# A change to a kernel

A Trainium2 kernel in Tile. Each change is traced through the code before it is run; then its result is given, and at the end why.

## The inputs

From the reference program:

~~~python
D_MODEL = 1024
BATCH = 1
SEQ = 256
DEPTH = 2
GRID_W = 64
Q_BLOCK = 128
HEAD_DIM = 64
ROPE_THETA = 10000.0
EPS = 1e-6
NEG_INF = -1e30
A_HEADS = 8
A_KV_HEADS = 2
B_HEADS = 8
B_BRANCHES = ((128, 1), (512, 4), (2048, 16))
NUM_BUCKETS = 32
REL_MAX_DISTANCE = 1024
C_HEADS = 16
C_Q_RANK = 256
C_KV_RANK = 128
C_NOPE_DIM = 64
C_ROPE_DIM = 32
C_V_DIM = 64
D_FF = 4 * D_MODEL
A_Q_W = A_HEADS * HEAD_DIM
A_KV_W = A_KV_HEADS * HEAD_DIM
B_W = B_HEADS * HEAD_DIM
AB_IN_W = A_Q_W + 2 * A_KV_W + 3 * B_W
AB_OUT_IN = A_Q_W + B_W
C_DOWN_W = C_Q_RANK + C_KV_RANK + C_ROPE_DIM
C_QK_DIM = C_NOPE_DIM + C_ROPE_DIM
C_OUT_IN = C_HEADS * C_V_DIM
N_EVEN = (DEPTH + 1) // 2
N_ODD = DEPTH // 2
N_EVEN_2 = (DEPTH + 1) // 2
N_ODD_2 = DEPTH // 2
MIX_WIDTH = D_MODEL
HALF = MIX_WIDTH // 2
ML_HEADS = 4
ML_HD = HALF // ML_HEADS
ML_CHUNK = 64
FOX_HEADS = 8
FOX_HD = HALF // FOX_HEADS
FOX_QBLOCK = 128
SSM_HEADDIM = 64
SSM_HEADS = HALF // SSM_HEADDIM
SSM_GROUPS = 2
SSM_CONV = 4
def setup_inputs(seed=0):
    out = dict(first_inputs(seed))
    for name, value in second_inputs(seed + 1).items():
        if name != "x":
            out[name + "_2"] = value
    return out
def setup_inputs(seed=0):
    import zlib
    import numpy as np
    out = dict(_drawn_inputs(seed))
    spreads = {}
    factors = {'norm_mix_g': 7.033,
     'a_q_norm_g': 8.0,
     'a_k_norm_g': 8.0,
     'c_q_norm_g': 8.0,
     'c_kv_norm_g': 8.0,
     'ev_ml_norm_2': 8.0,
     'od_conv_b_2': 8.0,
     'od_d_skip_2': 8.0,
     'od_ssm_norm_2': 8.0,
     'od_pool_b_2': 8.0,
     'od_pool_scale_2': 3.003,
     'ffn_conv_b_2': 6.512}
    for name, (base, spread) in spreads.items():
        noise = np.random.default_rng([zlib.crc32(name.encode()), seed]).standard_normal(out[name].shape)
        drawn = base * np.exp(spread * noise) if base else spread * noise
        out[name] = __import__('jax').numpy.asarray(drawn.astype(out[name].dtype))
    for name, factor in factors.items():
        out[name] = (out[name] * factor).astype(out[name].dtype)
    return out
~~~

## The kernel

This version passes the check below. Parts that the changes do not touch are left out, as marked.

~~~python
import math
from contextlib import ExitStack
import numpy as np
import concourse.bass as bass
import concourse.tile as tile
from concourse import mybir
from concourse._compat import with_exitstack
F32 = mybir.dt.float32
F32R = mybir.dt.float32r
AF = mybir.ActivationFunctionType
ALU = mybir.AluOpType
AX = mybir.AxisListType
P = 128
S = 256
D = 1024
KT = D // P
# ... lines 17 to 19 left out
RAWS = 3
# ... lines 21 to 25 left out
    return np.concatenate([np.arange(a, b) for a, b in spans])
def _mla_q_cols(pair):
    out = []
    for h in (2 * pair, 2 * pair + 1):
# ... lines 30 to 33 left out
        rope = [x1, x2, x2, x1]
        out += [nope, *rope] if h % 2 == 0 else [*rope, nope]
    return np.concatenate(out)
def weight_plan():
    plan = []
    def xs(name, idx, cols, kts=range(KT), nk=4):
# ... lines 40 to 56 left out
    def ffn(idx):
        cc = lambda t: _cols((128 * t, 128 * t + 128), (N_FF2 + 128 * t, N_FF2 + 128 * t + 128))
        xs("ffn_w_up_2", idx, np.concatenate([cc(0), cc(1)]))
        for i in range(1, 11):
            ws("ffn_w_up_2", idx, cc(2 * i))
            ws("ffn_w_up_2", idx, cc(2 * i + 1))
            if i >= 2:
                down("ffn_w_down_2", idx, [2 * (i - 2), 2 * (i - 2) + 1])
        for d in (9, 10):
            down("ffn_w_down_2", idx, [2 * d, 2 * d + 1])
# ... lines 67 to 96 left out
    xs("od_w_in_2", 0, np.arange(1544, 2056))
    down("od_w_out_2", 0, [4, 5, 6, 7, 0, 1, 2, 3])
    ffn(1)
    return plan
def lay_weights(inputs):
    parts, sizes = [], []
    src = {}
    def block(name, idx, kts, cols):
        key = (name, idx)
        if key not in src:
            w = np.asarray(inputs[name])[idx]
            src[key] = w.reshape(w.shape[0] // P, P, w.shape[1])
        w = src[key]
# ... lines 110 to 115 left out
    for name, idx, kts, cols in weight_plan():
        if "|" in name:
# ... lines 118 to 120 left out
            b = np.concatenate([block("c_w_uq", 0, [0, 1], qc), block("c_w_ukv", 0, [0], kn)], axis=1)
# ... lines 122 to 124 left out
        sizes.append(b.shape[1])
    return np.concatenate(parts), sizes
def shape_tables():
    f = np.float32
    t = {}
    def angles(pos, dim):
        inv = f(10000.0) ** (-np.arange(0, dim, 2, dtype=f) / f(dim))
        return pos.astype(f)[:, None] * inv[None, :].astype(f)
    def tok(a):
        return a.reshape(2, P, -1).transpose(1, 0, 2).reshape(P, -1).astype(f)
    row, col = np.repeat(np.arange(4), 64), np.tile(np.arange(64), 4)
    ang = np.concatenate([angles(row, 32), angles(col, 32)], axis=-1)
    c, s = np.cos(ang).astype(f), np.sin(ang).astype(f)
    t["rope_ax"] = np.concatenate([tok(np.concatenate([c, c], 1)), tok(np.concatenate([-s, s], 1))], axis=1)
    ang = angles(np.arange(S), 32)
    c, s = np.cos(ang).astype(f), np.sin(ang).astype(f)
    t["rope_k"] = np.concatenate([tok(np.concatenate([c, c], 1)), tok(np.concatenate([-s, s], 1))], axis=1)
    sc = f(96.0 ** -0.5)
    rope = np.concatenate([c.T, c.T, -s.T, s.T], 0) * sc
    ones = np.full((64, S), sc, f)
    t["rope_q"] = np.concatenate([np.concatenate([ones, rope], 0), np.concatenate([rope, ones], 0)], axis=1).astype(f)
    off = np.arange(-255, 256)
    n = np.abs(off)
    nf = np.maximum(n, 1).astype(f)
# ... lines 149 to 161 stand in the diff
    t["mask_s"] = np.concatenate([np.where(i[:, None] <= i[None, :], 0, NEG).astype(f), z], 1)
    pw = np.zeros((4, S, S), f)
    tt = np.arange(S)
    for g, w in enumerate((2, 4, 8, 16)):
        for a in range(S):
            lo = max(a + 1 - w, 0)
# ... lines 168 to 171 left out
    t["ident"] = np.eye(P, dtype=f)
    return {k: np.ascontiguousarray(v, dtype=f) for k, v in t.items()}
class Kern:
    def __init__(self, ctx, tc, a, sizes, stop=None):
# ... lines 176 to 178 left out
        self.wraw = pool("wraw", RAWS)
# ... lines 180 to 182 left out
        self.scrp = pool("scr", 1)
        self.gb = pool("gb", 2)
        self.tn = pool("tn", 24)
        psum = bass.MemoryType.PSUM
# ... lines 187 to 189 left out
        self.dram = pool("dram", 1, space=bass.MemoryType.DRAM)
        self.bg, self.bgcost, self.marks, self.deferred = [], 0.0, set(), []
        self.sizes = sizes
        self.off = np.concatenate([[0], np.cumsum([P * n for n in sizes])]).tolist()
        self.raw, self.w = {}, {}
        self.n_dma = self.n_split = self.n_free = 0
        self.freed = set()
        self.blocks = {}
        for i, (name, idx, *_) in enumerate(weight_plan()):
# ... lines 199 to 202 left out
    def ps(self, shape, kind="s"):
        pool = {"acc": self.p_acc, "s": self.p_s, "o": self.p_o}[kind]
        return pool.tile(shape, F32, tag=kind, name=kind)
    def scr(self, shape):
        return self.scrp.tile(shape, F32, tag="s4", name="s4", bufs=3)
    def scr2(self, shape):
        return self.scrp.tile(shape, F32, tag="s2", name="s2", bufs=5)
    def tiny(self, n):
        return self.tn.tile([P, n], F32, tag="tiny", name="tiny")
# ... lines 212 to 219 stand in the diff
                out=t[:, :n], in_=self.a["weights"][self.off[i]:self.off[i + 1]].rearrange("(p n) -> p n", p=P)
            )
            self.raw[i] = t
            self.n_dma += 1
    def split_step(self):
        i = self.n_split
        n = self.sizes[i]
# ... lines 227 to 231 left out
        raw = self.raw[i]
        a, b = self.part, min(self.part + SUB, n)
        self.nc.scalar.activation(out=hi[:, a:b], in_=raw[:, a:b], func=AF.Copy)
        self.nc.vector.tensor_tensor(out=lo[:, a:b], in0=raw[:, a:b], in1=hi[:, a:b].bitcast(F32), op=ALU.subtract)
        self.part = b
        if b == n:
            del self.raw[i]
            self.part = 0
            self.n_split += 1
            self.dmas()
    def can_split(self):
        return self.n_split < min(self.n_free + RING, len(self.sizes))
    def piece(self, name, nk):
        i = self.blocks[name].pop(0)
        while self.n_split <= i:
            assert self.can_split(), (name, i, self.n_free)
            self.split_step()
        n = self.sizes[i]
# ... lines 250 to 252 left out
    def free(self, *pieces):
        self.freed |= {p[0] for p in pieces}
        while self.n_free in self.freed:
            self.n_free += 1
    def tick(self, ns):
# ... lines 258 to 263 left out
        while self.bgcost > 0 and self.bg:
# ... lines 265 to 277 left out
    def later(self, ns):
        for e in self.deferred:
            e[0] -= ns
        while self.deferred and self.deferred[0][0] <= 0:
            self.deferred.pop(0)[1]()
    def defer(self, ns, fn):
        self.deferred.append([ns, fn])
    def flush(self):
        while self.deferred:
            self.deferred.pop(0)[1]()
    def wait(self, mark):
        while mark not in self.marks:
            yield None
    def need(self, *marks):
        for mark in marks:
            while mark not in self.marks:
# ... lines 294 to 297 left out
    def mm(self, out, lhsT, rhs, start=True, stop=True):
        self.nc.tensor.matmul(out, lhsT=lhsT, rhs=rhs, start=start, stop=stop)
    def tr(self, out, in_):
        self.nc.tensor.transpose(out, in_, self.ident)
    def mm3x(self, out, xh, xl, wh, wl, start, stop):
        self.mm(out, xh, wh, start, False)
        self.mm(out, xh, wl, False, False)
        self.mm(out, xl, wh, False, stop)
    def mm3w(self, out, xh, xl, wh, wl, start, stop):
        self.mm(out, wh, xh, start, False)
        self.mm(out, wh, xl, False, False)
        self.mm(out, wl, xh, False, stop)
    def split_from(self, hi, lo, src):
        self.nc.scalar.activation(out=hi, in_=src, func=AF.Copy)
        self.nc.vector.tensor_tensor(out=lo, in0=src, in1=hi.bitcast(F32), op=ALU.subtract)
    def xt_tile(self):
        t = self.xp.tile([P, 2, KT, S], F32R, tag="xt", name="xt")
        return t
    def unit_x(self, w, xt, ncols, npieces, post, mid=None, kind="acc"):
# ... lines 317 to 324 stand in the diff
                    pieces.append(self.piece(w, nk))
# ... lines 326 to 331 stand in the diff
                if h == 1:
                    self.free(pieces[j])
            post(h, acc)
    def unit_w(self, w, xt, post, kind="acc", nkt=KT):
        pc = self.piece(w, nkt)
        _, wh, wl = pc
        acc = self.ps([P, 2, S], kind)
        for j in range(2):
            for kt in range(nkt):
                self.mm3w(acc[:, j], xt[:, 0, kt], xt[:, 1, kt], wh[:, kt, j * P:j * P + P],
                          wl[:, kt, j * P:j * P + P], kt == 0, kt == nkt - 1)
                self.tick(3 * 109)
        self.free(pc)
        post(acc)
    def down_piece(self, acc, pc, x, h, start, stop, cs=(0, 1)):
        _, wh, wl = pc
# ... lines 348 to 354 left out
    def down_last(self, acc, pcs, xs, post, mid, start=False):
        n = len(pcs)
        for h in range(2):
            for c in range(2):
                for i in range(n):
                    if h == 1 and c == 1 and i == n - 1:
                        mid()
                    self.down_piece(acc, pcs[i], xs[i], h, start and i == 0, i == n - 1, (c,))
                post(h, c, acc[h][c])
# ... lines 364 to 383 stand in the diff
        return g
    def rms_part(self, h, g, dst):
        nc, res = self.nc, self.res
        ss = self.tiny(2)
        junk = self.scr2([P, 512])
        for c in range(2):
            nc.scalar.activation(out=junk, in_=res[:, h, c * 512:c * 512 + 512], func=AF.Square,
                                 accum_out=ss[:, c:c + 1])
        tot = self.tiny(1)
        nc.vector.tensor_tensor(out=tot, in0=ss[:, 0:1], in1=ss[:, 1:2], op=ALU.add)
        rs = self.rstd(tot, 1.0 / D, 0)
        for c in range(2):
            sl = slice(c * 512, c * 512 + 512)
            nc.vector.scalar_tensor_tensor(out=dst[:, sl], in0=res[:, h, sl], scalar=rs, in1=g[:, sl],
                                           op0=ALU.mult, op1=ALU.mult)
    def ln_part(self, h, g, b, st):
        nc, res = self.nc, self.res
        mv = self.tiny(2)
        nc.vector.bn_aggr(out=mv, in_=st)
        rs = self.rstd(mv[:, 1:2], 1.0, 1)
        for c in range(2):
            sl = slice(c * 512, c * 512 + 512)
            nc.vector.scalar_tensor_tensor(out=res[:, h, sl], in0=res[:, h, sl], scalar=mv[:, 0:1], in1=g[:, sl],
                                           op0=ALU.subtract, op1=ALU.mult)
            nc.vector.scalar_tensor_tensor(out=res[:, h, sl], in0=res[:, h, sl], scalar=rs, in1=b[:, sl],
                                           op0=ALU.mult, op1=ALU.add)
    def tr_half(self, src, xt, h, cs=(0, 1)):
        for c in cs:
            p = self.ps([P, 4, P])
            for k in range(4):
                kt = 4 * c + k
# ... lines 415 to 424 stand in the diff
            nu = 22
        else:
            nu = 16
        def up_mlp(u, p):
            r = self.lay.tile([P, 512], F32, tag="r", name="r", bufs=2)
            q = self.lay.tile([P, 512], F32, tag="q", name="q", bufs=2)
# ... lines 431 to 450 left out
        up = up_ffn if gated else up_mlp
        slot = (lambda u: u // 2) if gated else (lambda u: u)
# ... lines 453 to 459 left out
        self.unit_x(up_w, xt, 512, 2, post0, part_b, kind="s")
        for j in range(2):
            p = self.ps([P, 2, S])
# ... lines 463 to 467 left out
        for h in range(2):
            for c in range(2):
                acc[h][c] = self.ps([P, 512], "acc")
        def xof(d):
            return lambda k: (hT[:, d % 4, 0, k], hT[:, d % 4, 1, k])
        nd = nu // 2 if gated else nu
        last = []
        d = 0
        step = 2 if gated else 1
# ... lines 477 to 490 left out
    def exp_rows(self, p, src, nb, hh, n, scale=1.0):
# ... lines 492 to 496 left out
    def attend(self, npairs, prep, logits, v, out, name, add=None, causal=False):
# ... lines 498 to 500 left out
        def stage_s(i, h):
            n = P if causal and h == 0 else S
            ps = self.ps([P, 2, S])
            logits(i, h, ps)
            yield 2 * 4 * n / 2.4
            pr = self.scr2([P, 2, S])
            pm[i, h] = pr
            if add is None:
                nb = self.tiny(2)
                nc.vector.tensor_reduce(out=nb, in_=ps, axis=AX.X, op=ALU.max, negate=True)
                for j in range(2):
                    self.exp_rows(pr[:, j], ps[:, j], nb[:, j:j + 1], j, n)
            else:
                for j in range(2):
                    nb = self.tiny(1)
                    nc.vector.tensor_tensor_reduce(out=pr[:, j, :n], in0=ps[:, j, :n], in1=add(i, h, j), scale=-1.0,
                                                   scalar=3e38, op0=ALU.add, op1=ALU.min, accum_out=nb)
                    self.exp_rows(pr[:, j, :n], pr[:, j, :n], nb, j, n, scale=-1.0)
        def stage_t(i, h):
            if h == 0:
                pt[i] = self.scr([P, 2, 2, S])
            nk = 1 if causal and h == 0 else 2
            pr = pm.pop((i, h))
            ps = self.ps([P, 2, 2, P])
            for j in range(2):
                for k in range(nk):
                    self.tr(ps[:, j, k], pr[:, j, k * P:k * P + P])
            yield 2 * nk * 109
            dst = pt[i][:, :, 0:nk, h * P:h * P + P]
            if h == 0:
                nc.scalar.activation(out=dst, in_=ps[:, :, 0:nk], func=AF.Copy)
            else:
                nc.vector.tensor_copy(out=dst, in_=ps[:, :, 0:nk])
        def stage_o(i):
            t = pt.pop(i)
            o = self.ps([P, S], "o")
            if causal:
                for j in range(2):
                    self.mm(o, v(i, j, 0), t[:, j, 0], j == 0, False)
                for j in range(2):
                    self.mm(o[:, P:], v(i, j, 1), t[:, j, 1, P:], False, j == 1)
                yield 6 * 216
            else:
                for j in range(2):
                    for k in range(2):
                        self.mm(o, v(i, j, k), t[:, j, k], j + k == 0, j + k == 2)
                yield 4 * 432
# ... lines 548 to 587 stand in the diff
            nc.vector.scalar_tensor_tensor(out=self.res[:, h, sl], in0=self.res[:, h, sl], scalar=ALPHA, in1=acc,
# ... lines 589 to 595 stand in the diff
            if not last:
                box["xt"] = self.xt_tile()
# ... lines 598 to 606 stand in the diff
            self.need(*needs(order[d]))
            pc = self.piece(w, 2)
            for h in range(2):
# ... lines 610 to 615 stand in the diff
    def finish(self, stage):
        if self.stop == stage:
            for h in range(2):
                self.nc.sync.dma_start(out=self.a["out"][h * P:h * P + P, :], in_=self.res[:, h])
            return True
        return False
    def run(self):
        nc, a = self.nc, self.a
# ... lines 624 to 635 stand in the diff
        if self.finish("mix0"):
# ... lines 637 to 704 stand in the diff
                nc.gpsimd.tensor_tensor(out=tab[:, i, s], in0=rope[:, s],
                                        in1=gq[:, i, s].unsqueeze(1).to_broadcast([P, 2, 64]), op=ALU.mult)
        qaT = L([P, 4, S], "qT", bufs=2)
        kaT = L([P, 2, 2, S], "kaT")
        va = L([P, 2, 2, 192], "va")
# ... lines 710 to 730 stand in the diff
            return t1, rs, t2
        def post_q(h, acc):
            t1, rs, t2 = normed_rope(acc.rearrange("p (n d) -> p n d", d=64), 0, h, 8, 0.125)
            nc.vector.tensor_tensor(out=t2, in0=t1, in1=rs.unsqueeze(2).to_broadcast([P, 8, 64]), op=ALU.mult)
            def go():
                p = self.ps([P, 4, P])
# ... lines 737 to 740 left out
            self.defer(4000, go)
        def post_kv(h, acc):
            t1, rs, t2 = normed_rope(acc[:, :128].rearrange("p (n d) -> p n d", d=64), 1, h, 2, 1.0)
            kk = self.scr2([P, 2, 256])
            kv = kk.rearrange("p g (e d) -> p g e d", d=64)
            nc.gpsimd.memset(kv[:, :, 1:3], 0.0)
            for e in (0, 3):
                nc.vector.tensor_tensor(out=kv[:, :, e], in0=t1, in1=rs.unsqueeze(2).to_broadcast([P, 2, 64]), op=ALU.mult)
# ... lines 749 to 751 left out
            def go():
                p = self.ps([P, 2, 2, P])
# ... lines 754 to 756 left out
                nc.vector.tensor_copy(out=kaT[:, :, :, h * P:h * P + P], in_=p)
                if h == 1:
                    self.marks.add("ka")
            if h == 0:
                self.defer(2000, go)
# ... lines 762 to 767 stand in the diff
        out_b = lambda i: (oT[:, 0, 4 + i], oT[:, 1, 4 + i])
        def gqa():
            yield from self.wait("ka")
            def logits(i, h, p):
                for j in range(2):
                    self.mm(p[:, j], qaT[:, i, h * P:h * P + P], kaT[:, i // 2, j])
# ... lines 774 to 797 stand in the diff
            self.unit_w(("ab_w_in", 0), xt, lambda p, i=i: nc.scalar.activation(out=qbT[:, 2 * i:2 * i + 2], in_=p, func=AF.Copy, scale=0.125))
        def post_k(p, i):
            nc.scalar.activation(out=kbT[0:64, 2 * i:2 * i + 2, 0], in_=p[0:64], func=AF.Copy)
            nc.vector.tensor_copy(out=kbT[64:128, 2 * i:2 * i + 2, 1], in_=p[64:128])
        for i in range(2):
            self.unit_w(("ab_w_in", 0), xt, lambda p, i=i: post_k(p, i))
        def post_v(h, acc):
            vv = vb[:, h].rearrange("p g (e d) -> p g e d", d=64)
            nc.scalar.activation(out=vv[:, :, 0:3:2], in_=acc.rearrange("p (g e d) -> p g e d", g=4, e=2), func=AF.Copy)
            if h == 1:
                self.marks.add("vb")
# ... lines 809 to 812 left out
    def layer1(self, xt, part_b):
        nc, a, lay = self.nc, self.a, self.lay
        L = lambda shape, name, **k: lay.tile(shape, F32, tag=name, name=name, **k)
# ... lines 816 to 828 left out
        def post(h, acc):
            ss = self.tiny(2)
            junk = self.scr2([P, 256])
            nc.scalar.activation(out=junk, in_=acc[:, 0:256], func=AF.Square, accum_out=ss[:, 0:1])
            rs0 = self.rstd(ss[:, 0:1], 1.0 / 256, 0)
            nc.scalar.activation(out=junk[:, :P], in_=acc[:, 256:384], func=AF.Square, accum_out=ss[:, 1:2])
            rs1 = self.rstd(ss[:, 1:2], 1.0 / 128, 0)
            t = cn[h] = self.scr2([P, 512])
# ... lines 837 to 845 left out
            bc = lambda x: x.unsqueeze(1).to_broadcast([P, 4, 32])
            nc.vector.tensor_tensor(out=t[:, 384:512].rearrange("p (r d) -> p r d", d=32), in0=bc(t1), in1=bc(t2), op=ALU.add)
        def transposed(h):
            p = self.ps([P, 4, P])
# ... lines 850 to 854 left out
        def values(h, pc):
            _, wh, wl = pc
            t = slice(h * P, h * P + P)
            for c in range(2):
                acc = self.ps([P, 512], "acc")
# ... lines 860 to 864 left out
        self.unit_x(("c_w_down", 0), xt, 416, 2, post, part_b)
# ... lines 866 to 874 left out
        oT = self.xt_tile()
        qT = {}
        wq = {}
        def prep(i):
            if i % 2 == 0:
                wq[i // 2] = self.piece(("c_w_uq|c_w_ukv", 0), 1)
            _, wh, wl = wq[i // 2]
            wh, wl = wh[:, 0], wl[:, 0]
            pq, pk = self.ps([P, 2, S]), self.ps([P, S])
# ... lines 884 to 898 left out
        def logits(i, h, p):
            for j in range(2):
                self.mm(p[:, j], qT[i][:, j, h * P:h * P + P], kT[:, i % 2, j])
        self.bg.append(self.attend(8, prep, logits, lambda i, j, k: v[:, k, i, 64 * j:64 * j + P],
                                   lambda i: (oT[:, 0, i], oT[:, 1, i]), "c"))
        self.ratio = 3.0
        return self.project(("c_w_out", 0), oT, [0, 1, 2, 3], lambda d: [("c", 2 * d), ("c", 2 * d + 1)], self.close_rms("norm_mlp_g", D))
    def log1p_exp(self, shape, x, name):
# ... lines 907 to 923 stand in the diff
        L = lambda shape, name, **k: lay.tile(shape, F32, tag=name, name=name, **k)
        def rows(*src):
            t = self.gb.tile([P, D], F32, tag="g", name="g")
            for i, (nm, off, n) in enumerate(src):
                self.bcast(t[:, i * 512:i * 512 + n], nm, off, n)
# ... lines 929 to 940 left out
        b_mv, b_mo = rows(("ev_b_in_2", 1024, D))
# ... lines 942 to 945 left out
        self.unit_x(("ev_w_in_2", 0), xt, 512, 2, post_mv, part_b)
        gr = L([P, 2, 16], "gr")
        gtok = self.scr2([P, 2, 2, P])
        nc.gpsimd.memset(gtok, 0.0)
        gT = self.scr2([P, 2, S])
        gs = L([P, 3, S], "gs")
        gk = L([P, 2, 3, 12], "gk")
        def post_g(h, acc):
            nc.vector.tensor_tensor(out=gr[:, h], in0=acc[:, :16], in1=b16, op=ALU.add)
            if h:
                q = self.log1p_exp([P, 2, 12], gr[:, :, 4:16], "g")
                nc.vector.scalar_tensor_tensor(out=gtok[:, :, 1, 0:12], in0=gr[:, :, 4:16], scalar=0.0, in1=q,
                                               op0=ALU.min, op1=ALU.subtract)
                nc.vector.tensor_copy(out=gtok[:, :, 0, 0:4], in_=gr[:, :, 0:4])
                self.defer(5000, gates1)
        def gates1():
            p = self.ps([P, 2, S])
# ... lines 963 to 966 left out
            one = self.scr2([P, S])
# ... lines 968 to 970 left out
            nc.vector.tensor_tensor(out=g, in0=gT[:, 0], in1=f, op=ALU.subtract)
# ... lines 972 to 974 left out
            self.defer(3500, gates2)
# ... lines 976 to 998 left out
        hml = self.scr([P, 2, 512])
        gate = self.scr([P, 2, 512])
        st = L([P, 8, 6], "st")
        oT = self.xt_tile()
        def mlstm():
            yield from self.wait("mqk")
            yield from self.wait("gates")
            wt = {}
            def one(n):
                p = self.ps([P, 384])
                self.mm(p[:, 0:256], qk[:, n, 0:P], qk[:, 4 + n])
                self.mm(p[:, 256:384], qk[:, n, P:], qk[:, 4 + n, P:])
                m = self.ps([P, S])
                self.mm(m, self.ident[:, n:n + 1].to_broadcast([P, P]), gs[:, 2])
                yield 1080
                w = self.scr2([P, 384])
# ... lines 1015 to 1021 left out
            def two(n):
                w = wt.pop(n)
                o = self.ps([P, 2, 130], "o")
                self.mm(o[:, 0, 0:129], w[:, 0:P], mv[:, 0, n, 0:129])
                self.mm(o[:, 1, 0:129], w[:, P:256], mv[:, 0, n, 0:129], True, False)
                self.mm(o[:, 1, 0:129], w[:, 256:384], mv[:, 1, n, 0:129], False, True)
                yield 660
                d = self.tiny(2)
# ... lines 1030 to 1033 left out
                nc.vector.tensor_tensor(out=dst, in0=o[:, :, 0:P], in1=d.unsqueeze(2).to_broadcast([P, 2, P]), op=ALU.mult)
                for h in range(2):
                    nc.vector.bn_stats(out=st[:, 4 * h + n], in_=hml[:, h, n * P:n * P + P])
            for n in range(5):
                if n < 4:
                    yield from one(n)
                if n:
                    yield from two(n - 1)
# ... lines 1042 to 1050 stand in the diff
                    dst = hml[:, h, n * P:n * P + P]
                    m = 4 * h + n
                    nc.vector.tensor_scalar(out=dst, in0=dst, scalar1=mvar[:, m, 0:1], scalar2=rs[:, m:m + 1],
                                            op0=ALU.subtract, op1=ALU.mult)
                nc.vector.tensor_tensor(out=hml[:, h], in0=hml[:, h], in1=gate[:, h], op=ALU.mult)
            for x in range(8):
                yield 500
            for h in range(2):
                p = self.ps([P, 4, P])
# ... lines 1060 to 1077 left out
        b_fq, b_fk = rows(("ev_b_in_2", 2056, D))
        fT = [None, L([P, 8, S], "t8b")]
        def post_fkq(kq, b):
            def post(h, acc):
                t = self.scr([P, 8, 66])
# ... lines 1083 to 1088 left out
                def go():
                    for c in range(2):
                        p = self.ps([P, 4, P])
# ... lines 1092 to 1097 left out
                self.defer(1000, go)
            return post
# ... lines 1100 to 1112 left out
        def fox():
            yield from self.wait("fv")
            yield from self.wait("fqk")
# ... lines 1116 to 1126 left out
    def layer3(self, xt, part_b):
        nc, a, lay = self.nc, self.a, self.lay
        L = lambda shape, name, **k: lay.tile(shape, F32, tag=name, name=name, **k)
# ... lines 1130 to 1217 left out
        y = self.scr([P, 2, 512])
        gm = L([P, 2, 384], "gm")
        oT = self.xt_tile()
        sn = L([P, 512], "sn")
        self.bcast(sn, "od_ssm_norm_2", 0, 512)
        def ssd():
            yield from self.wait("dt")
            for g in range(2):
                p = self.ps([P, 384])
                self.mm(p[:, 0:256], bT[:, g, 0:P], cT[:, g])
                self.mm(p[:, 256:384], bT[:, g, P:], cT[:, g, P:])
# ... lines 1229 to 1231 left out
            def one(n):
                m = self.ps([P, S])
                self.mm(m, self.ident[:, n:n + 1].to_broadcast([P, P]), acs)
                yield 432
                w = wt[n] = self.scr2([P, 384])
# ... lines 1237 to 1243 left out
            yield from self.wait("x")
            o = None
            for n in range(9):
                if n < 8:
                    yield from one(n)
# ... lines 1249 to 1252 left out
                if m % 4 == 0:
                    o = self.ps([P, 2, 256], "o")
                sl, so = slice(64 * m, 64 * m + 64), slice(64 * (m % 4), 64 * (m % 4) + 64)
                self.mm(o[:, 0, so], w[:, 0:P], xd[:, 0, sl])
                self.mm(o[:, 1, so], w[:, P:256], xd[:, 0, sl], True, False)
                self.mm(o[:, 1, so], w[:, 256:384], xd[:, 1, sl], False, True)
                yield 640
                if m % 4 == 3:
                    g = m // 4
                    sg = slice(256 * g, 256 * g + 256)
                    for h in range(2):
                        v4 = lambda t: t[:, h, sg].rearrange("p (n d) -> p n d", d=64)
                        nc.gpsimd.tensor_tensor(out=v4(x), in0=v4(x),
# ... lines 1266 to 1277 stand in the diff
                yield 600
            for h in range(2):
                p = self.ps([P, 4, P])
                for k in range(4):
                    self.tr(p[:, k], y[:, h, k * P:k * P + P])
                t = slice(h * P, h * P + P)
# ... lines 1284 to 1294 left out
        u = self.scr([P, 2, 512])
# ... lines 1296 to 1298 left out
        def pools():
            for i in range(2):
                p = self.ps([P, 2, S])
                for j in range(2):
                    g = 2 * i + j
                    self.mm(p[:, j], u[:, 0, g * P:g * P + P], pw0[:, g], True, False)
                    self.mm(p[:, j, P:], u[:, 1, g * P:g * P + P], pw1[:, g], False, True)
                yield 1300
                t = self.scr2([P, 2, S])
                nc.scalar.activation(out=t, in_=p, func=AF.Copy)
                for _ in range(2):
                    yield 500
                q = self.ps([P, 2, S])
                for j in range(2):
                    self.mm(q[:, j], pw[:, 2 * i + j], t[:, j])
                yield 860
                for j in range(2):
                    g = 2 * i + j
                    r = self.scr2([P, S])
# ... lines 1318 to 1326 left out
def tile_two_blocks(ctx: ExitStack, tc: tile.TileContext, a, sizes, stop=None):
    k = Kern(ctx, tc, a, sizes, stop)
# ... lines 1329 to 1333 left out
def kernel(**inputs):
# ... lines 1335 to 1346 left out
    w, sizes = lay_weights(inp)
# ... lines 1348 to 1368 left out
~~~

## The check

Each version is built for the chip and then run in the instruction-level simulator with its race detector on. The run must end, and the outputs must be finite and agree with the reference within bounds. A version can fail by a data race, a semaphore race, a deadlock, NaN or inf, wrong values, a read of memory that it has not written, or a refusal by the build. The simulator fills memory that was never written with NaN and refuses most reads of bytes that still belong to an earlier tile. Tile gives a tile its slot at its first write; tiles of one tag take their slots in the order in which the code first writes them, while other ready work may be reordered; a deadlock over slots is found when the kernel is built.

## Change 1, to the kernel above

~~~diff
--- before.py
+++ after.py
@@ -149,13 +149,13 @@
     large = 8 + (np.log(nf / f(8)) / f(math.log(128.0)) * f(8)).astype(np.int32)
     large = np.minimum(large, 15)
     bucket = np.where(off > 0, 16, 0) + np.where(n < 8, n, large)
-    oh = np.zeros((P, 512), f)
+    oh = np.zeros((32, 512), f)
     oh[bucket, np.arange(511)] = 1.0
     t["onehot"] = oh
     cnt = (n <= 64).astype(int) + (off % 4 == 0) + (off % 16 == 0)
     lnc = np.full(512, NEG, f)
     lnc[:511] = np.where(cnt > 0, np.log(np.maximum(cnt, 1)), NEG)
-    t["lncount"] = np.broadcast_to(lnc, (P, 512)).astype(f)
+    t["lncount"] = np.broadcast_to(lnc, (8, 512)).astype(f)
     i = np.arange(P)
     z = np.zeros((P, P), f)
     t["mask_q"] = np.concatenate([z, np.where(i[None, :] <= i[:, None], 0, NEG).astype(f)], 1)
@@ -212,8 +212,8 @@
     def bcast(self, out, name, off, n):
         src = self.a[name]
         self.nc.sync.dma_start(out=out, in_=bass.AP(tensor=src.tensor, offset=src.offset + off, ap=[[0, P], [1, n]]))
-    def dmas(self):
-        while self.n_dma < min(self.n_split + RAWS, len(self.sizes)):
+    def dmas(self, n=RAWS):
+        while self.n_dma < min(self.n_split + n, len(self.sizes)):
             i, n = self.n_dma, self.sizes[self.n_dma]
             t = self.wraw.tile([P, PIECE], F32, tag="raw", name="raw")
             self.nc.sync.dma_start(
@@ -317,8 +317,6 @@
         nk = KT // npieces
         pieces = []
         for h in range(2):
-            if h == 1 and mid:
-                mid()
             acc = self.ps([P, 512], kind)
             for j in range(npieces):
                 if h == 0:
@@ -326,6 +324,8 @@
                 _, wh, wl = pieces[j]
                 for k in range(nk):
                     kt = j * nk + k
+                    if mid and h == 0 and kt == KT - 2:
+                        mid()
                     self.mm3x(acc[:, :ncols], xt[:, 0, kt, h * P:h * P + P], xt[:, 1, kt, h * P:h * P + P],
                               wh[:, k], wl[:, k], kt == 0, kt == KT - 1)
                     self.tick(3 * max(ncols, 256) / 2.4)
@@ -364,20 +364,11 @@
         self.free(*pcs)
     def rstd(self, ss, scale, eps):
         nc = self.nc
-        sd, rs = self.tiny(1), self.tiny(1)
+        n = ss.shape[-1]
+        sd, rs = self.tiny(n), self.tiny(n)
         nc.scalar.activation(out=sd, in_=ss, func=AF.Sqrt, scale=scale, bias=self.eps[:, eps:eps + 1])
         nc.vector.reciprocal(out=rs, in_=sd)
         return rs
-    def rstd_dve(self, out, x, n):
-        nc = self.nc
-        I32 = mybir.dt.int32
-        y, u = out, self.tiny(n)
-        nc.vector.tensor_scalar(out=y.bitcast(I32), in0=x.bitcast(I32), scalar1=-0.5, scalar2=float(0x5F3759DF),
-                                op0=ALU.mult, op1=ALU.add)
-        for i in range(4):
-            nc.vector.tensor_tensor(out=u, in0=y, in1=y, op=ALU.mult)
-            nc.vector.scalar_tensor_tensor(out=u, in0=u, scalar=0.5, in1=x, op0=ALU.mult, op1=ALU.mult)
-            nc.vector.scalar_tensor_tensor(out=y, in0=u, scalar=1.5, in1=y, op0=ALU.subtract, op1=ALU.mult)
     def gain(self, name, off):
         g = self.gb.tile([P, D], F32, tag="g", name="g")
         self.bcast(g, name, off, D)
@@ -415,10 +406,11 @@
                 self.tr(p[:, k], src[:, kt * P:kt * P + P])
             t = slice(h * P, h * P + P)
             self.split_from(xt[:, 0, 4 * c:4 * c + 4, t], xt[:, 1, 4 * c:4 * c + 4, t], p)
-    def ffn(self, xt, part_b, gated, layer, post, mid):
+    def ffn(self, xt, part_b, gated, layer, load, post, mid):
         up_w, down_w = [((n + "_2") if gated else n, layer) for n in (("ffn_w_up", "ffn_w_down") if gated else ("mlp_w1", "mlp_w2"))]
         nc = self.nc
         hT = self.xp.tile([P, 4, 2, 2, S], F32R, tag="xt", name="hT")
+        load()
         if gated:
             cw = self.lay.tile([P, 22, 2, 4], F32, tag="cw", name="cw")
             nc.sync.dma_start(out=cw, in_=self.a["ffn_conv"][layer].rearrange("p (t g f) -> p t g f", t=22, g=2))
@@ -548,40 +540,42 @@
             hi, lo = out(i)
             self.split_from(hi, lo, o)
             self.marks.add((name, i))
-        for i in range(npairs + 1):
+        for i in range(npairs + 2):
             if i < npairs:
                 yield from prep(i)
                 yield from stage_s(i, 0)
-            if i:
-                yield from stage_t(i - 1, 1)
+            if 1 <= i <= npairs:
+                yield from stage_t(i - 1, 0)
+            if i >= 2:
+                yield from stage_o(i - 2)
             if i < npairs:
                 yield from stage_s(i, 1)
-            if i:
-                yield from stage_o(i - 1)
-            if i < npairs:
-                yield from stage_t(i, 0)
+            if 1 <= i <= npairs:
+                yield from stage_t(i - 1, 1)
     def close_rms(self, name, off, in_place=False):
         nc = self.nc
-        g = self.gain(name, off)
         src = [None, None]
         box = {}
+        def load():
+            box["g"] = self.gain(name, off)
         def post(h, c, acc):
             sl = slice(c * 512, c * 512 + 512)
             nc.vector.tensor_tensor(out=self.res[:, h, sl], in0=acc, in1=self.res[:, h, sl], op=ALU.add)
             if c == 1:
                 src[h] = self.res[:, h] if in_place else self.scr([P, D])
-                self.rms_part(h, g, src[h])
+                self.rms_part(h, box["g"], src[h])
         def mid():
             box["xt"] = self.xt_tile()
             self.tr_half(src[0], box["xt"], 0)
         def part_b():
             self.tr_half(src[1], box["xt"], 1)
-        return post, mid, part_b, box
+        return load, post, mid, part_b, box
     def close_ln(self, which, layer, last=False):
         nc = self.nc
-        g = self.gain(f"{which}_g_2", layer * D)
-        b = self.gain(f"{which}_b_2", layer * D)
         box = {}
+        def load():
+            box["g"] = self.gain(f"{which}_g_2", layer * D)
+            box["b"] = self.gain(f"{which}_b_2", layer * D)
         st = [self.tiny(12), self.tiny(12)]
         def post(h, c, acc):
             sl = slice(c * 512, c * 512 + 512)
@@ -589,7 +583,7 @@
                                            op0=ALU.mult, op1=ALU.add)
             nc.vector.bn_stats(out=st[h][:, 6 * c:6 * c + 6], in_=self.res[:, h, sl])
             if c == 1:
-                self.ln_part(h, g, b, st[h])
+                self.ln_part(h, box["g"], box["b"], st[h])
                 if last:
                     nc.sync.dma_start(out=self.a["out"][h * P:h * P + P, :], in_=self.res[:, h])
         def mid():
@@ -598,9 +592,9 @@
                 self.tr_half(self.res[:, 0], box["xt"], 0)
         def part_b():
             self.tr_half(self.res[:, 1], box["xt"], 1)
-        return post, mid, part_b, box
+        return load, post, mid, part_b, box
     def project(self, w, oT, order, needs, close):
-        post, mid, part_b, box = close
+        load, post, mid, part_b, box = close
         acc = [[self.ps([P, 512], "acc") for _ in range(2)] for _ in range(2)]
         x = lambda d: (lambda k: (oT[:, 0, order[d] * 2 + k], oT[:, 1, order[d] * 2 + k]))
         for d in range(2):
@@ -610,6 +604,7 @@
                 self.down_piece(acc, pc, x(d), h, d == 0, False)
             self.free(pc)
         self.need(*needs(order[2]), *needs(order[3]))
+        load()
         pcs = [self.piece(w, 2), self.piece(w, 2)]
         self.down_last(acc, pcs, [x(2), x(3)], post, mid)
         return part_b, box
@@ -624,12 +619,14 @@
         self.res = self.big.tile([P, 2, D], F32, name="res")
         self.ident = self.const.tile([P, P], F32, name="ident")
         self.eps = self.const.tile([P, 2], F32, name="eps")
-        for h in range(2):
-            nc.sync.dma_start(out=self.res[:, h], in_=a["x"][h * P:h * P + P, :])
-        nc.sync.dma_start(out=self.ident, in_=a["ident"])
         nc.vector.memset(self.eps[:, 0:1], 1e-6)
         nc.vector.memset(self.eps[:, 1:2], 1e-5)
+        nc.scalar.preload_act_table(AF.Sqrt)
+        nc.sync.dma_start(out=self.res[:, 0], in_=a["x"][0:P, :])
         g0 = self.gain("norm_mix_g", 0)
+        nc.sync.dma_start(out=self.ident, in_=a["ident"])
+        self.dmas(1)
+        nc.sync.dma_start(out=self.res[:, 1], in_=a["x"][P:S, :])
         self.dmas()
         with self.tc.tile_pool(name="l0", bufs=1) as self.lay:
             part_b, box = self.layer0(g0)
@@ -637,68 +634,65 @@
             return
         close = self.close_rms("norm_mix_g", D)
         with self.tc.tile_pool(name="f0", bufs=1) as self.lay:
-            self.ffn(box["xt"], part_b, False, 0, close[0], close[1])
+            self.ffn(box["xt"], part_b, False, 0, *close[:3])
         if self.finish("mlp0"):
             return
-        part_b, box = close[2:]
+        part_b, box = close[3:]
         with self.tc.tile_pool(name="l1", bufs=1) as self.lay:
             part_b, box = self.layer1(box["xt"], part_b)
         if self.finish("mix1"):
             return
         close = self.close_rms("final_norm_g", 0, in_place=True)
         with self.tc.tile_pool(name="f1", bufs=1) as self.lay:
-            self.ffn(box["xt"], part_b, False, 1, close[0], close[1])
+            self.ffn(box["xt"], part_b, False, 1, *close[:3])
         if self.finish("first"):
             return
-        part_b, box = close[2:]
+        part_b, box = close[3:]
         with self.tc.tile_pool(name="l2", bufs=1) as self.lay:
             part_b, box = self.layer2(box["xt"], part_b)
         if self.finish("mix2"):
             return
         close = self.close_ln("ln2", 0)
         with self.tc.tile_pool(name="f2", bufs=1) as self.lay:
-            self.ffn(box["xt"], part_b, True, 0, close[0], close[1])
+            self.ffn(box["xt"], part_b, True, 0, *close[:3])
         if self.finish("ffn0"):
             return
-        part_b, box = close[2:]
+        part_b, box = close[3:]
         with self.tc.tile_pool(name="l3", bufs=1) as self.lay:
             part_b, box = self.layer3(box["xt"], part_b)
         if self.finish("mix3"):
             return
         close = self.close_ln("ln2", 1, last=True)
         with self.tc.tile_pool(name="f3", bufs=1) as self.lay:
-            self.ffn(box["xt"], part_b, True, 1, close[0], close[1])
+            self.ffn(box["xt"], part_b, True, 1, *close[:3])
     def layer0(self, g0):
         nc, a, lay = self.nc, self.a, self.lay
         L = lambda shape, name, **k: lay.tile(shape, F32, tag=name, name=name, **k)
-        rb = L([32, 8], "rb")
-        oh = self.scr2([P, 512])
-        lnc = self.scr2([P, 512])
-        nc.sync.dma_start(out=rb, in_=a["rel_bias"])
-        nc.sync.dma_start(out=oh, in_=a["onehot"])
-        nc.sync.dma_start(out=lnc, in_=a["lncount"])
-        rope = self.scr2([P, 2, 2, 64])
+        xt = self.xt_tile()
+        xs = [self.scr([P, D]) for _ in range(2)]
+        for h in range(2):
+            self.rms_part(h, g0, xs[h])
+        self.tr_half(xs[0], xt, 0)
+        rope, gq = self.scr2([P, 2, 2, 64]), self.scr2([P, 2, 2, 64])
         nc.sync.dma_start(out=rope, in_=a["rope_ax"].rearrange("p (s h d) -> p s h d", s=2, h=2))
-        gq = self.scr2([P, 2, 2, 64])
         for i, nm in enumerate(("a_q_norm_g", "a_k_norm_g")):
             self.bcast(gq[:, i, 0], nm, 0, 64)
             self.bcast(gq[:, i, 1, 0:32], nm, 32, 32)
             self.bcast(gq[:, i, 1, 32:64], nm, 0, 32)
-        xt = self.xt_tile()
-        xs = [self.scr([P, D]) for _ in range(2)]
-        for h in range(2):
-            self.rms_part(h, g0, xs[h])
-            if h == 0:
-                bp = self.ps([8, 512])
-                self.mm(bp, rb, oh[:32])
-                f8 = self.scr2([8, 512])
-                nc.vector.tensor_tensor(out=f8, in0=bp, in1=lnc[:8], op=ALU.add)
-                self.tr_half(xs[0], xt, 0)
+        rb, tmp = L([32, 8], "rb"), L([32, 3, 512], "vb")
+        oh, lnc, f8 = tmp[:, 0], tmp[:8, 1], tmp[:8, 2]
+        nc.sync.dma_start(out=rb, in_=a["rel_bias"])
+        nc.sync.dma_start(out=oh, in_=a["onehot"])
+        nc.sync.dma_start(out=lnc, in_=a["lncount"])
         fd = self.dram.tile([8, 512], F32, name="fd")
         gd = self.dram.tile([8, P * 512], F32, name="gd")
-        nc.sync.dma_start(out=fd, in_=f8)
-        fda = fd[:, :]
-        nc.sync.dma_start(out=gd[:, :].rearrange("h (p j) -> h p j", p=P), in_=fda.unsqueeze(1).to_broadcast([8, P, 512]))
+        def biases():
+            p = self.ps([8, 512])
+            self.mm(p, rb, oh)
+            nc.vector.tensor_tensor(out=f8, in0=p, in1=lnc, op=ALU.add)
+            nc.sync.dma_start(out=fd, in_=f8)
+            nc.sync.dma_start(out=gd[:, :].rearrange("h (p j) -> h p j", p=P),
+                              in_=fd[:, :].unsqueeze(1).to_broadcast([8, P, 512]))
         tab = L([P, 2, 2, 2, 64], "tab")
         for i in range(2):
             for s in range(2):
@@ -710,21 +704,19 @@
         nc.gpsimd.memset(va, 0.0)
         qbT = L([P, 4, S], "qT", bufs=2)
         kbT = L([P, 4, 2, S], "kbT")
-        vb = L([P, 2, 4, 192], "vb")
         nc.gpsimd.memset(kbT, 0.0)
-        nc.gpsimd.memset(vb, 0.0)
         oT = self.xt_tile()
+        self.defer(3000, biases)
         def normed_rope(src, i, h, n, scale):
             sq, t1, t2 = (self.scr2([P, n, 64]) for _ in range(3))
-            ss, rs = self.tiny(n), self.tiny(n)
+            ss = self.tiny(n)
             nc.scalar.activation(out=sq, in_=src, func=AF.Square)
             bc = lambda x: x.unsqueeze(1).to_broadcast([P, n, x.shape[-1]])
+            nc.vector.tensor_reduce(out=ss, in_=sq, axis=AX.X, op=ALU.add)
+            rs = self.rstd(ss, 1.0 / 64, 0)
             nc.vector.tensor_tensor(out=t1, in0=src, in1=bc(tab[:, i, 0, h]), op=ALU.mult)
             nc.vector.tensor_tensor(out=t2[:, :, 0:32], in0=src[:, :, 32:64], in1=bc(tab[:, i, 1, h, 0:32]), op=ALU.mult)
             nc.vector.tensor_tensor(out=t2[:, :, 32:64], in0=src[:, :, 0:32], in1=bc(tab[:, i, 1, h, 32:64]), op=ALU.mult)
-            nc.vector.tensor_reduce(out=ss, in_=sq, axis=AX.X, op=ALU.add)
-            nc.vector.tensor_scalar(out=ss, in0=ss, scalar1=1.0 / 64, scalar2=1e-6, op0=ALU.mult, op1=ALU.add)
-            self.rstd_dve(rs, ss, n)
             if scale != 1.0:
                 nc.vector.tensor_scalar(out=rs, in0=rs, scalar1=scale, scalar2=None, op0=ALU.mult)
             nc.vector.tensor_tensor(out=t1, in0=t1, in1=t2, op=ALU.add)
@@ -762,6 +754,8 @@
             else:
                 self.defer(3500, go)
         self.unit_x(("ab_w_in", 0), xt, 512, 2, post_q, lambda: self.tr_half(xs[1], xt, 1))
+        vb = L([P, 2, 4, 192], "vb")
+        nc.gpsimd.memset(vb, 0.0)
         self.unit_x(("ab_w_in", 0), xt, 256, 1, post_kv)
         none = lambda i: iter(())
         out_a = lambda i: (oT[:, 0, i], oT[:, 1, i])
@@ -774,24 +768,24 @@
             yield from self.attend(4, none, logits, lambda i, j, k: va[:, k, i // 2, 64 * j:64 * j + P], out_a, "a")
         ft = {}
         def load_f(i):
-            for j in range(2):
-                t = self.scr2([P, 384])
-                g = gd[2 * i + j:2 * i + j + 1, :]
-                nc.sync.dma_start(out=t, in_=bass.AP(tensor=g.tensor, offset=g.offset + 127, ap=[[511, P], [1, 384]]))
-                ft[i, j] = t
+            t = self.scr([P, 2, 384]) if i == 2 else self.gb.tile([P, 2, 384], F32, tag="g", name="ft")
+            g = gd[2 * i:2 * i + 2, :]
+            nc.sync.dma_start(out=t, in_=bass.AP(tensor=g.tensor, offset=g.offset + 127, ap=[[511, P], [P * 512, 2], [1, 384]]))
+            ft[i] = t
         def dil():
             yield from self.wait("vb")
-            load_f(0)
             def prep(i):
-                if i:
-                    load_f(i)
+                if i == 2:
+                    load_f(3)
                 return
                 yield
             def logits(i, h, p):
                 for j in range(2):
                     self.mm(p[:, j], qbT[:, i, h * P:h * P + P], kbT[:, i, j])
-            add = lambda i, h, j: ft[i, j][:, P:P + S] if h == 0 else ft[i, j][:, 0:S]
+            add = lambda i, h, j: ft[i][:, j, P:P + S] if h == 0 else ft[i][:, j, 0:S]
             yield from self.attend(4, prep, logits, lambda i, j, k: vb[:, k, i, 64 * j:64 * j + P], out_b, "b", add=add)
+        for i in range(3):
+            load_f(i)
         self.bg += [gqa(), dil()]
         self.ratio = 0.8
         for i in range(2):
@@ -907,17 +901,19 @@
         nc = self.nc
         T = lambda n: self.lay.tile(shape, F32, tag=name + n, name=name + n)
         e, z, z2, q = T("e"), T("z"), T("z2"), T("q")
+        gp = nc.gpsimd
         nc.scalar.activation(out=e, in_=x, func=AF.Abs)
         nc.scalar.activation(out=e, in_=e, func=AF.Exp, scale=-1.0)
         nc.vector.tensor_scalar(out=z, in0=e, scalar1=2.0, scalar2=None, op0=ALU.add)
         nc.vector.reciprocal(out=z, in_=z)
-        nc.vector.tensor_tensor(out=z, in0=z, in1=e, op=ALU.mult)
-        nc.vector.tensor_tensor(out=z2, in0=z, in1=z, op=ALU.mult)
-        nc.vector.tensor_scalar(out=q, in0=z2, scalar1=1.0 / 17, scalar2=None, op0=ALU.mult)
-        for n in (15, 13, 11, 9, 7, 5, 3):
-            nc.vector.scalar_tensor_tensor(out=q, in0=q, scalar=1.0 / n, in1=z2, op0=ALU.add, op1=ALU.mult)
-        nc.vector.scalar_tensor_tensor(out=q, in0=q, scalar=1.0, in1=z, op0=ALU.add, op1=ALU.mult)
-        nc.vector.tensor_scalar(out=q, in0=q, scalar1=2.0, scalar2=None, op0=ALU.mult)
+        gp.tensor_tensor(out=z, in0=z, in1=e, op=ALU.mult)
+        gp.tensor_tensor(out=z2, in0=z, in1=z, op=ALU.mult)
+        gp.tensor_scalar(out=q, in0=z2, scalar1=1.0 / 17, scalar2=1.0 / 15, op0=ALU.mult, op1=ALU.add)
+        for n in (13, 11, 9, 7, 5, 3, 1):
+            gp.tensor_tensor(out=q, in0=q, in1=z2, op=ALU.mult)
+            gp.tensor_scalar(out=q, in0=q, scalar1=1.0 / n, scalar2=None, op0=ALU.add)
+        gp.tensor_tensor(out=q, in0=q, in1=z, op=ALU.mult)
+        gp.tensor_scalar(out=q, in0=q, scalar1=2.0, scalar2=None, op0=ALU.mult)
         return q
     def layer2(self, xt, part_b):
         nc, a, lay = self.nc, self.a, self.lay
@@ -1042,9 +1038,7 @@
             mvar = L([P, 8, 2], "mvar")
             for n in range(8):
                 nc.vector.bn_aggr(out=mvar[:, n], in_=st[:, n])
-            var, rs = self.tiny(8), self.tiny(8)
-            nc.vector.tensor_scalar(out=var, in0=mvar[:, :, 1], scalar1=1e-5, scalar2=None, op0=ALU.add)
-            self.rstd_dve(rs, var, 8)
+            rs = self.rstd(mvar[:, :, 1], 1.0, 1)
             yield from self.wait("mo")
             for h in range(2):
                 for n in range(4):
@@ -1266,12 +1260,11 @@
                                                 in1=b8[:, 2, 4 * g:4 * g + 4].unsqueeze(2).to_broadcast([P, 4, 64]), op=ALU.mult)
                         nc.vector.tensor_tensor(out=y[:, h, sg], in0=o[:, h], in1=x[:, h, sg], op=ALU.add)
                         nc.vector.tensor_tensor(out=y[:, h, sg], in0=y[:, h, sg], in1=zs[:, h, sg], op=ALU.mult)
-            ss, rs = self.tiny(2), self.tiny(2)
+            ss = self.tiny(2)
             for h in range(2):
                 junk = self.scr2([P, 512])
                 nc.scalar.activation(out=junk, in_=y[:, h], func=AF.Square, accum_out=ss[:, h:h + 1])
-            nc.vector.tensor_scalar(out=ss, in0=ss, scalar1=1.0 / 512, scalar2=1e-5, op0=ALU.mult, op1=ALU.add)
-            self.rstd_dve(rs, ss, 2)
+            rs = self.rstd(ss, 1.0 / 512, 1)
             for h in range(2):
                 nc.vector.scalar_tensor_tensor(out=y[:, h], in0=y[:, h], scalar=rs[:, h:h + 1], in1=sn, op0=ALU.mult, op1=ALU.mult)
             for _ in range(8):
~~~

### Trace

1. Inventory, in the diff's order.
   - `shape_tables`: `onehot` becomes (32, 512) and `lncount` (8, 512).
   - `dmas(self, n=RAWS)`: the bound becomes a parameter, on tag `raw`.
   - `unit_x`: `mid()` moves into the h = 0 group at `kt == KT - 2`.
   - `rstd`: n columns wide; `rstd_dve` is removed, and three callers move to `rstd`.
   - `ffn`, `close_rms`, `close_ln`, `project`, `run`: a `load` closure takes the `g` tiles later; the tuples grow to five.
   - `attend`: a deeper pipeline over tags `s2`, `s4`, PSUM `s` and `o`.
   - `run` start: reordered DMAs and `preload_act_table`.
   - `layer0`: `tmp` shares tag `vb`; `biases` is deferred; `load_f` uses `g` and `s4`.
   - `log1p_exp`: moves to GpSimd.

2. Tables. `bucket` is at most 16 + 15 = 31, so 32 rows hold it. `oh = tmp[:, 0]` is [32, 512], `lnc = tmp[:8, 1]` is [8, 512], `rb` is [32, 8]. The matmul contracts 32 rows into [8, 512] fp32, one 2 KiB bank. Rows 8 to 31 of `tmp[:, 1]` and `tmp[:, 2]` are unwritten and unread.

3. `dmas`. The loop tests `self.n_split + n`, and its body sets `i, n = self.n_dma, self.sizes[self.n_dma]`. On `dmas(1)` the first trip tests 0 < 1; then n is a piece size, mostly at least hundreds, so the second trip tests 1 < min(size, len). Most pieces' DMAs are thus traced in this one call, not one. Does that read or overwrite anything wrongly? Each piece has its own tile, `self.raw[i] = t`, and its own range of `weights`. Later calls do nothing until the splits come near `n_dma`.

4. Does it deadlock over three `raw` slots? Piece 3's DMA needs piece 0's slot, which is released after piece 0's split; that split reads only piece 0 and writes a ring slot. Ring slots are freed by matmuls that need `res[:, 1]`, whose DMA now comes later in the code. Those DMAs write other tags, so as ready work they may go ahead of a DMA waiting for a slot. No split depends on a later raw piece, so the graph has no cycle. The shadowed name changes the prefetch bound only; it rests on that reordering.

5. `unit_x`. With nk = 4, kt = 6 falls at j = 1, k = 2; with nk = 8, at j = 0, k = 6. The h = 0 matmuls read xt columns 0 to 127; `mid` writes columns 128 to 255, read only at h = 1. Its transposes land in other tiles than `acc`, hence other banks, and do not clear the open group's bits: the Trainium skill's PSUM page limits that clearing to the bank written. In `ffn`, `acc` is also kind `s`; the two transpose tiles are each evacuated without waiting for `acc`.

6. `rstd`. `mvar[:, :, 1]` has shape [P, 8], so `sd` and `rs` are [P, 8]. The eps indices: 0 is 1e-6 for `normed_rope`, 1 is 1e-5 for `mvar` and the SSM norm; scales 1/64, 1.0, 1/512 match the removed lines. Both eps columns are set before use. A Sqrt activation and VectorE's reciprocal are what the Trainium skill's ScalarE page advises in place of Rsqrt, there with the reciprocal first.

7. Tuples. `ffn(..., *close[:3])` passes load, post, mid in the signature's order; `close[3:]` gives part_b, box. `project` calls `load()` before `down_last`, whose `post` reads `box["g"]`. `ffn` calls `load()` at its start, before its posts. `close_ln` takes both `g` slots; previous gains were read in code before that.

8. `attend`, npairs = 4. i = 0: s(0,0), s(0,1). i = 1: s(1,0), t(0,0), s(1,1), t(0,1). i = 2: s(2,0), t(1,0), o(0), s(2,1), t(1,1). i = 4: t(3,0), o(2), t(3,1). i = 5: o(3). Every pair is transposed in both halves before its `stage_o`, and each mark is set once. Live `pr` tiles peak at three of five `s2` slots. Live `pt` tiles peak at two, where one was enough before.

9. `s4` has three slots. In layer 0, xs[0] and xs[1] are done after `mid`; ft[2] is held until s(2,1) of `dil`; two `pt` tiles make exactly three. pt[2] of `gqa` is written at i = 3, after o(0) at i = 2, so from a free pool it takes the slot of pt[0]. In `dil`, pt[1] is written with pt[0] and ft[2] live: three again. In layer 2, `hml` and `gate` take two; whether `fox` starts only after `mlstm` is in left-out lines.

10. `g` has two slots. g0 is read by both `rms_part` calls; ft[0] takes the free slot, ft[1] that of g0. `load_f(3)` at `prep(2)` follows s(0,1) and s(1,1), the last reads of ft[0] and ft[1]. The closing gain follows without depending on itself.

11. Who writes `gd` before `load_f`? `biases` is deferred by 3000; each tick of the first unit is 3 × 512 / 2.4 = 640, so after about five ticks of sixteen it is due, if `tick` feeds `later`; that body is left out, but post_q's `go` needs the same drive. `biases` is at the front of the queue. `load_f` stands after both units. Address: 127 + 511 × 127 + 383 = 65407, under 65536 per head; within row p the index is 127 − p + j, from 0 to 510. Strides [511, 512 × 128, 1] match [P, 2, 384].

12. Tag `vb`. `tmp` is 3 × 512 × 4 = 6144 bytes per partition; `vb` is 2 × 4 × 192 × 4 = 6144. The memset of `vb` follows the unit in which `biases` last uses `tmp`, so it waits for the DMA of `f8`, which needs nothing later on GpSimd. `post_v` writes come after the memset.

13. `log1p_exp`. q = z2/17 + 1/15, then times z2 plus 1/13 down to 1/1, then times 2z: the same series. All operands are SBUF fp32, legal for GpSimd, and Tile orders consecutive uses.

14. `preload_act_table(AF.Sqrt)` is a new call without operands; the Trainium skill does not say whether the builder offers it. It touches no tile.

15. Forecast. No certain fault appears. The riskiest new accesses are the over-eager `raw` DMAs, closed by per-piece tiles and slots granted at first write with other work free to pass, and ft[2] beside two `pt` tiles, closed by `stage_o(i - 2)` preceding the next `pt` write. The residue is a slot deadlock through unseen lines. The version is expected to pass.

Verdict before the run: it passes the check (chance of passing: 66 in 100).

### Result

The version deadlocked.

~~~text
DeadlockException: Deadlock detected!
Tile raw_108 (needed by I-109, InstDMACopy from kernel.py::219) is waiting for a slot of tag 'raw' (without tag= or offset=, a tile's tag is its name) of pool 'wraw' (bufs=3); all of that tag's slots are held by raw_102, raw_104, raw_106.
If the tiles on a line above must be live at the same time, raise bufs= for their tag or give some of them another tag.
  line 1358, in kernel: with _tile.TileContext(nc) as tc:
~~~

## Trying a fix

The message says that raw_108, first written by the DMA at line 219, finds the three 'raw' slots held by raw_102, raw_104 and raw_106, likely pieces 0 to 2. `dmas(self, n=RAWS)` set this off: the body's `i, n = self.n_dma, self.sizes[self.n_dma]` overwrites the bound, so `self.dmas(1)` traces most pieces' DMAs before any split. Step 3 saw this; step 4 dismissed it. The fourth DMA needs piece 0's split. The likely cycle: that split follows `rms_part(1, ...)` on ScalarE, which reads `res[:, 1]`, whose DMA now follows raw_108's on `nc.sync`. A repair can keep each raw write after the split that releases its slot. Renaming the parameter does so and keeps the early first piece; more slots would not suffice.

~~~diff
--- before.py
+++ after.py
@@ -213,6 +213,6 @@
         src = self.a[name]
         self.nc.sync.dma_start(out=out, in_=bass.AP(tensor=src.tensor, offset=src.offset + off, ap=[[0, P], [1, n]]))
-    def dmas(self, n=RAWS):
-        while self.n_dma < min(self.n_split + n, len(self.sizes)):
+    def dmas(self, ahead=RAWS):
+        while self.n_dma < min(self.n_split + ahead, len(self.sizes)):
             i, n = self.n_dma, self.sizes[self.n_dma]
             t = self.wraw.tile([P, PIECE], F32, tag="raw", name="raw")
~~~

The bound now stays fixed: `dmas(1)` traces one piece, the later `dmas()` brings the count to three, and each finished split admits one more, after the last reads of the tile it replaces. No new tile or space is added. The remaining risk is a fault that this early deadlock hid, such as the counts of `s2` and `s4` under the deeper `attend`, or the reused `vb` slot. The printed orders close these, so a pass is likely. Chance of passing: 77 in 100.

The patched version passed the check.

The pass confirms that keeping the bound apart from the body's `n` is enough; it does not confirm the ScalarE and `nc.sync` cycle, which no run isolated, and the patched version was not run on a chip. The patch cures the fault and gives up no part of the change. "more slots would not suffice" holds here: with a slot for every piece no raw DMA would wait for one, but a slot takes `PIECE` fp32 values, 8192 bytes a partition, and so many do not fit in SBUF. Renaming the `n` that the body assigns would mend the same fault. "The printed orders close these" claims too much: step 9 leaves the `s4` count of layer 2 to left-out lines, so there only the pass speaks for it.

## Why change 1 failed

Under `tc.manual_schedule()`, in which this kernel runs, what decides is where a first write over a full tag stands in the code: the split that releases its slot must not depend on work queued behind that write. The check's text permits reordering of ready work but promises none. Before the change the bound was the constant `RAWS`, so the body's assignment to `n` was harmless, and the DMAs of both halves of `self.res` were traced before any piece's.

On a chip. The build stops while the instructions are being ordered, so no program exists and nothing reaches a chip.

The trace in hindsight. Step 3 found the shadowed name and the burst of DMAs. Step 4 dismissed it: "so as ready work they may go ahead of a DMA waiting for a slot". The check's text says only that ready work may be reordered; the step took that permission as a promise that `res[:, 1]` would pass.

Step 4 also followed what a split reads and writes, but left out what stands before it on its engines. `layer0` runs `rms_part` for both halves before `unit_x` reaches `piece`. Tracing that chain would have shown a likely cycle before the run. The deadlock makes "so the graph has no cycle" and "The shadowed name changes the prefetch bound only" false, and step 15 repeats the error in "with other work free to pass". Its "No certain fault appears" is false as well. If the likely cycle is the real one, "No split depends on a later raw piece" in step 4 fails too: piece 0's split then waits, through ScalarE and `nc.sync`, on work queued behind a later piece's DMA. The patched version changed only that name and passed, so no second fault that the check can see lay behind it.

To carry over. When a loop's bound becomes a parameter, check that the body does not reassign that name; if it lets more first writes of a tag be traced than the tag has slots, check whether the work that releases them depends on a later first write of that tag or on anything traced later on the same queue, and do not count on reordering to save it.
